# A change to a kernel

A Trainium2 kernel in Tile. Each change is traced through the code before it is run; then its result is given, and at the end why.

## The inputs

From the reference program:

~~~python
D_MODEL = 2048
BATCH = 1
SEQ = 512
DEPTH = 1
HEAD_DIM = 64
A_Q_HEADS = 12
A_KV_HEADS = 4
A_GROUP = A_Q_HEADS // A_KV_HEADS
WINDOW = 128
BLOCK = 128
B_HEADS = 12
C_HEADS = 4
C_HEAD_DIM = 128
MEM_TOKENS = 256
N_BRANCHES = 3
A_WIDTH = A_Q_HEADS * HEAD_DIM
A_KV_WIDTH = A_KV_HEADS * HEAD_DIM
B_WIDTH = B_HEADS * HEAD_DIM
C_WIDTH = C_HEADS * C_HEAD_DIM
EPS = 1e-6
NEG = -1e30
IN_SIZES = (A_WIDTH, A_KV_WIDTH, A_KV_WIDTH, A_WIDTH,
            B_WIDTH, B_WIDTH, B_WIDTH, B_WIDTH, B_HEADS,
            C_WIDTH, C_WIDTH,
            N_BRANCHES * D_MODEL)
IN_WIDTH = sum(IN_SIZES)
IN_OFFSETS = tuple(int(o) for o in np.cumsum(IN_SIZES)[:-1])
kernel_name = "hybrid_swa_fox_memory_gated_block"
_drawn_inputs = setup_inputs
def setup_inputs(seed: int = 0) -> dict:
    key = jax.random.key(seed)
    ks = jax.random.split(key, 20)
    f32 = jnp.float32
    nrm = lambda k, shape: jax.random.normal(k, shape, f32)
    return {
        "x": nrm(ks[0], (BATCH, SEQ, D_MODEL)),
        "mem": nrm(ks[1], (BATCH, MEM_TOKENS, D_MODEL)),
        "norm_gain": 1.0 + 0.02 * nrm(ks[2], (DEPTH, D_MODEL)),
        "mem_norm_gain": 1.0 + 0.02 * nrm(ks[3], (DEPTH, D_MODEL)),
        "w_in": nrm(ks[4], (DEPTH, D_MODEL, IN_WIDTH)) * D_MODEL ** -0.5,
        "b_forget": 3.0 + 0.5 * nrm(ks[5], (DEPTH, B_HEADS)),
        "q_gain_a": 1.0 + 0.02 * nrm(ks[6], (DEPTH, HEAD_DIM)),
        "k_gain_a": 1.0 + 0.02 * nrm(ks[7], (DEPTH, HEAD_DIM)),
        "sinks_a": 0.5 * nrm(ks[8], (DEPTH, A_Q_HEADS)),
        "q_gain_b": 1.0 + 0.02 * nrm(ks[9], (DEPTH, HEAD_DIM)),
        "k_gain_b": 1.0 + 0.02 * nrm(ks[10], (DEPTH, HEAD_DIM)),
        "q_gain_c": 1.0 + 0.02 * nrm(ks[11], (DEPTH, C_HEAD_DIM)),
        "k_gain_c": 1.0 + 0.02 * nrm(ks[12], (DEPTH, C_HEAD_DIM)),
        "w_mem_kv": nrm(ks[13], (DEPTH, D_MODEL, 2 * C_WIDTH)) * D_MODEL ** -0.5,
        "w_branch_a": nrm(ks[14], (DEPTH, A_WIDTH, D_MODEL)) * A_WIDTH ** -0.5,
        "w_branch_b": nrm(ks[15], (DEPTH, B_WIDTH, D_MODEL)) * B_WIDTH ** -0.5,
        "w_branch_c": nrm(ks[16], (DEPTH, C_WIDTH, D_MODEL)) * C_WIDTH ** -0.5,
        "w_out": nrm(ks[17], (DEPTH, D_MODEL, D_MODEL)) * D_MODEL ** -0.5,
    }
def setup_inputs(seed=0):
    import zlib
    import numpy as np
    out = dict(_drawn_inputs(seed))
    spreads = {}
    factors = {'norm_gain': 8.0,
     'mem_norm_gain': 8.0,
     'b_forget': 2.972,
     'q_gain_a': 8.0,
     'k_gain_a': 8.0,
     'sinks_a': 200.0,
     'q_gain_b': 8.0,
     'k_gain_b': 8.0,
     'q_gain_c': 8.0,
     'k_gain_c': 8.0}
    for name, (base, spread) in spreads.items():
        noise = np.random.default_rng([zlib.crc32(name.encode()), seed]).standard_normal(out[name].shape)
        drawn = base * np.exp(spread * noise) if base else spread * noise
        out[name] = __import__('jax').numpy.asarray(drawn.astype(out[name].dtype))
    for name, factor in factors.items():
        out[name] = (out[name] * factor).astype(out[name].dtype)
    return out
~~~

## The kernel

This version passes the check below. Parts that the changes do not touch are left out, as marked.

~~~python
import heapq
import itertools
from contextlib import ExitStack
import numpy as np
import concourse.bass as bass
import concourse.tile as tile
from concourse import mybir
from concourse._compat import with_exitstack
from concourse.masks import make_identity
F32 = mybir.dt.float32
F32R = mybir.dt.float32r
AF = mybir.ActivationFunctionType
# ... lines 13 to 15 left out
P = 128
D = 2048
S = 512
M = 256
KT = D // P
NT = S // P
EPS = 1e-6
NEG = -1e30
QA, KA, VA, ZA = 0, 768, 1024, 1280
QB, KB, VB, ZB, FB = 2048, 2816, 3584, 4352, 5120
QC, ZC, GATE = 5132, 5644, 6156
UK = 2
# ... lines 28 to 34 stand in the diff
@with_exitstack
def tile_hybrid_block(ctx, tc, xT, x, memT, mem, ng, mng, w_in, b_forget, gqa, gka, sinks, gqb, gkb, gqc, gkc,
                      w_mem, w_a, w_b, w_c, w_out, relm, out):
# ... lines 38 to 47 stand in the diff
    cp.tile([P, 96], F32, name="lead")
    ident = cp.tile([P, P], F32, name="ident")
# ... lines 50 to 57 stand in the diff
    mngt = cp.tile([P, KT], F32, name="mngt")
    ac.dma_start(out=ngt, in_=ng)
    gains = {}
    mhalf = cp.tile([P, 8], F32, name="mhalf")
    po.memset(mhalf, -0.5)
    ac.activation(relt[:, :8], mhalf, AF.Exp)
    def late_constants():
        sy.dma_start(out=mngt, in_=mng)
        sy.dma_start(out=bfor, in_=b_forget.partition_broadcast(P))
        sy.dma_start(out=nsink, in_=sinks.partition_broadcast(P))
        later(20, lambda: po.tensor_scalar(nsink, nsink, -1.0, None, op0=ALU.mult))
        sy.dma_start(out=relt, in_=relm)
# ... lines 70 to 85 left out
    ysd = {n: nc.dram_tensor(f"ys_{n}", (k * P, S), F32, kind="Internal").ap() for n, k in (("A", 6), ("B", 6), ("C", 4))}
    gdr = [nc.dram_tensor(f"gates_{i}", (S, D), F32, kind="Internal").ap() for i in range(3)]
    ytd = nc.dram_tensor("y_T", (D, S), F32, kind="Internal").ap()
    cnt = [0]
    agenda, seq = [], itertools.count()
    clock = [0.0]
    def at_slot(t, f):
        heapq.heappush(agenda, (t, next(seq), f))
    def later(dt, f):
        at_slot(clock[0] + dt, f)
    def tick():
        clock[0] += 0.5
        while agenda and agenda[0][0] <= clock[0]:
            heapq.heappop(agenda)[2]()
        for c in list(chains):
            c.advance()
    def flush():
# ... lines 103 to 109 stand in the diff
            free[n] += 1
    class Chain:
        def __init__(self, base, steps):
            self.base = base
            self.steps = list(steps)
            chains.append(self)
        def advance(self):
            while self.steps and self.base + self.steps[0][0] <= clock[0]:
                o, takes, f = self.steps[0]
                if any(free[n] < takes.count(n) for n in takes):
                    self.base = clock[0] + 0.5 - o
                    return
                for n in takes:
                    free[n] -= 1
                self.steps.pop(0)
# ... lines 125 to 136 stand in the diff
                src = w[r0:r0 + 2 * P, c0:c0 + cn].rearrange("(k p) n -> p k n", p=P)
            else:
# ... lines 139 to 148 stand in the diff
            if cnt[0] < 2:
                low()
            else:
                later(0.5 + 0.5 * i, low)
            res.append((hi, lo, n))
        return res
    def psum_pj(name):
        return ps.tile([P, 512], F32, tag="pj", bufs=4, name=name)
# ... lines 157 to 169 stand in the diff
                name, segs, kind, act, evac, pre, u, nu, banks = self.units[j]
                if pre is not None and kind != "mem":
# ... lines 172 to 185 stand in the diff
            last = u == nu - 1
            if kind == "mem":
                work = [(2 * c + t, c, 0, t) for c in range(2) for t in range(2)]
            elif last:
                work = [(b, k, k, b) for b in range(4) for k in range(UK)]
            else:
                work = [(b, k, k, b) for k in range(UK) for b in range(4)]
# ... lines 193 to 197 left out
            fresh = set(banks) if u == 0 else set()
            seqs = []
            for b, w, k, t in work:
                hi, lo, n = ws[w]
# ... lines 202 to 211 left out
            done = 0
# ... lines 213 to 226 left out
    tokp = tok.__enter__()
    early = tc.tile_pool(name="early", bufs=1)
    earlyp = early.__enter__()
    acc = earlyp.tile([P, UK, S], F32, name="acc")
    def x_part(u, t, k):
        g = ngt[:, u * UK + k:u * UK + k + 1]
        ac.activation(ah[u][:, k, :], t[:, k, :], AF.Copy, scale=g)
        return lambda: ve.scalar_tensor_tensor(out=al[u][:, k, :], in0=t[:, k, :], scalar=g, in1=f32(ah[u][:, k, :]),
# ... lines 235 to 249 stand in the diff
            low()
            res.append((hi, lo, n))
        later(1, lambda: ac.activation(acc, t, AF.Square))
        return res
    def load_x(u):
        if u == 0:
            return
        t = earlyp.tile([P, UK, S], F32, tag="xraw", bufs=3, name=f"xraw{u}")
        sy.dma_start(out=t, in_=xT[u * UK * P:(u + 1) * UK * P, :].rearrange("(k p) n -> p k n", p=P))
# ... lines 259 to 287 left out
        def load(t, c):
            r = earlyp.tile([P, 1024], F32, tag="xtok", bufs=2, name=f"xt{t}{c}")
            sy.dma_start(out=r, in_=mem[t * P:(t + 1) * P, c * 1024:(c + 1) * 1024])
            later(10, lambda: ac.activation(r, r, AF.Square, accum_out=ss[:, t, c:c + 1]))
# ... lines 292 to 301 left out
    def normalise(t, nh, hd, name, wait, bare=None):
# ... lines 303 to 319 left out
        later(wait + 3, scale)
    toks = {}
    klt, kcnt = [], [0]
    def evac_qk(key, tag, n, hd, bufs, scale=rstd, nt=NT, after=None, wait=0.5):
        nh = n // hd
        state = {}
        def f(b, pb, c0=0):
            if after is not None:
                after(b, pb)
            if b == 0:
                state["t"] = tokp.tile([P, nt, n], F32, tag=tag, bufs=bufs, name=f"t_{key}")
            t = state["t"]
            if scale is None:
                ac.copy(t[:, b, :], pb[:, c0:c0 + n])
            else:
                ac.activation(t[:, b, :], pb[:, c0:c0 + n], AF.Copy, scale=scale[:, b:b + 1])
            normalise(t[:, b, :], nh, hd, f"{key}{b}", wait, b if scale is None else None)
            if b == nt - 1:
                toks[key] = t
        return f
    def evac_v(key, nh):
        state = {}
        def f(b, pb, c0=0):
            if b == 0:
                state["v"] = tokp.tile([P, NT, nh, P], F32R, tag="V", bufs=1, name=f"V_{key}")
            v = state["v"]
            n = nh * 64
            src = pb[:, c0:c0 + n].rearrange("p (h d) -> p h d", d=64)
            ac.activation(v[:, b, :, 0:64], src, AF.Copy, scale=rstd[:, b:b + 1])
            ve.scalar_tensor_tensor(out=v[:, b, :, 64:128], in0=src, scalar=rstd[:, b:b + 1],
                                    in1=f32(v[:, b, :, 0:64]), op0=ALU.mult, op1=ALU.subtract)
            if b == NT - 1:
                toks[key] = v
# ... lines 353 to 355 left out
        ve.scalar_tensor_tensor(out=fl[:, b, :], in0=pb[:, 384:396], scalar=rstd[:, b:b + 1], in1=bfor,
                                op0=ALU.mult, op1=ALU.add)
# ... lines 358 to 387 left out
        rows = earlyp.tile([12, S], F32, name="f_rows")
# ... lines 389 to 392 left out
        ve.tensor_tensor_scan(cr, rows, zero, 0.0, op0=ALU.add, op1=ALU.add)
        sy.dma_start(out=cdram, in_=cr)
# ... lines 395 to 404 left out
    at = Attn()
    def tbank(name):
        return ps.tile([P, 512], F32, tag="T", bufs=2, name=name)
    def sbank(name):
        return ps.tile([P, 512], F32, tag="S", bufs=2, name=name)
    def avbank(name):
        return ps.tile([P, 512], F32, tag="T", bufs=2, name=name)
# ... lines 412 to 433 left out
    def split(dst_hi, dst_lo, src):
        ac.copy(dst_hi, src)
        def low():
            ve.tensor_tensor(dst_lo, src, f32(dst_hi), op=ALU.subtract)
            release("T")
        later(0.5, low)
    def pv_out(av, dst, half, name):
        def copy():
            tmp = tokp.tile([P, 512], F32, tag="sc", bufs=2, name=name)
            ac.copy(tmp[0:64, :], av[64:128, :])
            later(1, lambda: add(tmp))
        def add(tmp):
            ve.tensor_tensor(dst, av[0:64, :], tmp[0:64, :], op=ALU.add)
            release("T")
        later(0.5, copy)
# ... lines 449 to 455 left out
    def head_B(h, kv):
# ... lines 457 to 475 left out
        def sb(i):
            n = (i + 1) * P
            bi = at.p.tile([P, S], F32, tag="bias", bufs=2, name=f"biB{h}_{i}")
# ... lines 479 to 482 left out
        def s2(g):
            p = s["p"]
            if g == 0:
                s["hi"] = at.p.tile([P, 1280], F32R, tag="PH", bufs=1, name=f"phB{h}")
                s["lo"] = at.p.tile([P, 1280], F32R, tag="PL", bufs=1, name=f"plB{h}")
# ... lines 488 to 495 left out
            split(s["hi"][:, o:o + n], s["lo"][:, o:o + n], tb[:, :n])
        def s3():
            q, kh, kl, v, hv, cb = kv()
            av = avbank(f"avB{h}")
            for j in range(NT):
                n = S - j * P
# ... lines 502 to 508 stand in the diff
        steps = [(o[2], ["bias"], lambda: sb(0)), (o[3], ["bias"], lambda: sb(1)), (o[4], ["P"], lambda: s1(0)),
                 (o[5], [], lambda: s1(1)), (o[6], ["bias"], lambda: sb(2)), (o[7], ["bias"], lambda: sb(3)),
                 (o[8], [], lambda: s1(2)), (o[9], [], lambda: (s1(3), done())),
                 (o[10], ["T", "PT"], lambda: s2(0)), (o[11], ["T"], lambda: s2(1)),
                 (o[12], ["T"], lambda: (s2(2), release("P"))), (o[13], ["T"], lambda: (s3(), release("PT")))]
        return steps
    slopes = np.exp2((np.float32(-8.0) * np.arange(1, 13, dtype=np.float32) / np.float32(12)).astype(np.float32)).astype(np.float32)
    def head_A(h, kv):
        s = {}
        def s1(pr):
            q, kh, kl, v, hv = kv()
            if pr == 0:
                bi = s["bi"] = at.p.tile([P, S], F32, tag="bias", bufs=2, name=f"biA{h}")
                po.tensor_scalar(bi[:, :256], relt, -float(slopes[h]), None, op0=ALU.mult)
                p = at.p.tile([P, 1280], F32, tag="P", bufs=2, name=f"pA{h}")
# ... lines 524 to 526 left out
            bi, den, pv = s["bi"], s["den"], s["p"]
# ... lines 528 to 539 left out
        def s2(g):
            pv = s["p"]
            if g == 0:
                s["hi"] = at.p.tile([P, 1280], F32R, tag="PH", bufs=1, name=f"phA{h}")
                s["lo"] = at.p.tile([P, 1280], F32R, tag="PL", bufs=1, name=f"plA{h}")
# ... lines 545 to 553 left out
            split(s["hi"][:, o:o + c], s["lo"][:, o:o + c], tb[:, :c])
        def s3():
            q, kh, kl, v, hv = kv()
            av = avbank(f"avA{h}")
            for j in (0, 2, 1, 3):
                n = 256 if j < 3 else 128
# ... lines 560 to 566 stand in the diff
        return [(o[2], ["P", "bias"], lambda: s1(0)), (o[3], [], lambda: (s1(1), done())), (o[4], ["T", "PT"], lambda: s2(0)),
                (o[5], ["T"], lambda: (s2(1), release("P"))), (o[6], ["T"], lambda: (s3(), release("PT")))]
    def head_C(h, kv):
        s = {}
        def s1(pr):
            qh, ql, kh, kl, vh, vl = kv()
            if pr == 0:
                p = at.p.tile([P, 1280], F32, tag="P", bufs=2, name=f"pC{h}")
# ... lines 575 to 586 left out
            for i in (2 * pr, 2 * pr + 1):
                later(0.5, lambda i=i: ac.activation(pv[:, i, :], sb[:, i % 2, :], AF.Exp, bias=nm[:, i % 2:i % 2 + 1],
                                                     scale=1.0, accum_out=den[:, i:i + 1]))
                later(2, lambda i=i: scaled(pv[:, i, :], den, i))
        def s2(j):
            pv = s["p"]
            if j == 0:
                s["hi"] = at.p.tile([P, 1280], F32R, tag="PH", bufs=1, name=f"phC{h}")
                s["lo"] = at.p.tile([P, 1280], F32R, tag="PL", bufs=1, name=f"plC{h}")
# ... lines 596 to 599 left out
        def s3():
            qh, ql, kh, kl, vh, vl = kv()
            av = avbank(f"avC{h}")
            c = slice(h * P, (h + 1) * P)
            n = 0
            for j in range(2):
                ph, pl = s["hi"][:, j * S:(j + 1) * S], s["lo"][:, j * S:(j + 1) * S]
# ... lines 607 to 613 stand in the diff
                    sy.dma_start(out=ysd["C"][h * P:(h + 1) * P, :], in_=y)
                later(1, mul)
            else:
                later(1, lambda: ac.copy(y, av))
            later(1, lambda: release("T"))
        def done():
# ... lines 620 to 625 left out
        for base, steps in zip(bases, heads, strict=True):
            Chain(t0 + base, steps)
    def heads_B(part):
        cache = {}
        def prep(pr, which):
            if which == "q":
                cb = at.p.tile([P, 2, S], F32, tag="cb", bufs=2, name=f"cb{part}{pr}")
# ... lines 633 to 636 left out
            src = toks[f"{which}B{part}"]
# ... lines 638 to 693 left out
    def two(f, g, split_at):
        def e(b, pb):
            f(b, pb, 0)
            g(b, pb, split_at)
        return e
    def b_chunks(part):
        c = part * 384
        st.add(f"qB{part}", [(w_in, QB + c, 384)], "tok", act_x, KT,
               evac_qk(f"qB{part}", "tq", 384, 64, 2, **({} if part else {"scale": None, "wait": 12})),
               None if part else load_x)
        segs = [(w_in, KB + c, 384)] + ([] if part else [(w_in, FB, 12)])
# ... lines 705 to 710 left out
    for part in range(2):
# ... lines 712 to 723 left out
        sy.dma_start(out=tv, in_=memT[u * UK * P:(u + 1) * UK * P, :].rearrange("(k p) n -> p k n", p=P))
# ... lines 725 to 737 left out
    ev_mk = evac_qk("mk", "tk", 512, 128, 1, scale=mrstd, nt=2, wait=3)
# ... lines 739 to 748 left out
        ve.scalar_tensor_tensor(out=v[:, 1, t, :], in0=pb, scalar=mrstd[:, t:t + 1], in1=f32(v[:, 0, t, :]),
                                op0=ALU.mult, op1=ALU.subtract)
# ... lines 751 to 753 left out
    zorder = (("B", 0), ("B", 2), ("B", 4), ("C", 0), ("A", 0), ("A", 2), ("A", 4), ("C", 2))
    zcol = {"A": ZA, "B": ZB, "C": ZC}
    ahead = {("C", 0)}
    def evac_z(c):
        state, fin, mul = {}, [], []
# ... lines 759 to 767 stand in the diff
            if e == 0:
                return
            if not pre:
                later(0.5, lambda: ve.tensor_tensor(y, y, z, op=ALU.mult))
            fin.append(lambda: ac.activation(z, y if pre else z, AF.Sigmoid))
            def last():
                ve.tensor_tensor(y, y, z, op=ALU.mult)
                if not pre:
                    sy.dma_start(out=ysd[br][i * P:(i + 2) * P, :].rearrange("(k p) n -> p k n", p=P), in_=y)
            mul.append(last)
            if b == 3:
                later(1, lambda: [g() for g in fin])
                later(4, mul[0])
                later(5, mul[1])
        return f
    def add_z(c):
        segs = [(w_in, zcol[br] + i * P, 2 * P) for br, i in zorder[2 * c:2 * c + 2]]
# ... lines 785 to 791 left out
    n_pm = len(st.units)
    for c in range(2, 4):
        add_z(c)
    n_p5 = len(st.units)
    gp = []
    NP = KT // 2
# ... lines 798 to 919 stand in the diff
                for h in range(2):
                    sy.dma_start(out=result(h, t), in_=seeds[tiles_of(t)[h], c:c + 1024].rearrange("p (a n) -> p a n", a=2))
                    seen.update({(h, t, 0), (h, t, 1)})
        def ev(m, t, o):
# ... lines 924 to 949 stand in the diff
            def fin():
                for h, r in enumerate((r0, r1)):
                    ac.activation(r, r, AF.Sigmoid)
# ... lines 953 to 961 stand in the diff
    n_gates = len(late.units)
# ... lines 963 to 979 stand in the diff
            self.cg, self.bi, self.p, self.banks, self.g = cg, bi, p, banks, g
# ... lines 981 to 999 stand in the diff
            first, last = self.p == 0, self.p == npair - 1
            if first:
                for b in range(4):
                    tag = "pj" if ucnt[0] % 2 == 0 else ("T", "T", "S", "S")[b]
                    self.banks[b] = ps.tile([P, 512], F32, tag=tag, bufs=4 if tag == "pj" else 2, name=f"u{br}{self.cg}_{b}")
                self.banks["tag"] = "pj" if ucnt[0] % 2 == 0 else "T"
                ucnt[0] += 1
            count = [0]
# ... lines 1008 to 1022 stand in the diff
            ve.tensor_tensor(g, o, g, op=ALU.mult)
# ... lines 1024 to 1029 stand in the diff
            banks = []
            for j in range(2):
                bank = ps.tile([P, 512], F32, tag=tag, bufs=4 if tag == "pj" else 2, name=f"yt{u}_{j}")
                for b in range(4):
# ... lines 1034 to 1044 stand in the diff
    for cg in range(4):
        for bi, (br, w, npair, gi, base) in enumerate(BR):
            banks, g = {}, {}
            for p in range(npair):
                late.units.append(Branch(cg, bi, p, banks, g))
    n_branch = len(late.units)
    def outputs(cpair):
        c = cpair * 1024
        cols = slice(c, c + 1024)
# ... lines 1054 to 1062 stand in the diff
        for k in range(lo, hi):
            st.run(k)
    manual = tc.manual_schedule(engines={mybir.EngineType.PE, mybir.EngineType.DVE, mybir.EngineType.Activation, mybir.EngineType.Pool})
    manual.__enter__()
    wz = earlyp.tile([P, S], F32R, name="wz")
    ve.memset(rstdb, 0.0)
    ve.tensor_copy(wz, rstdb)
    wb = tbank("warm_up")
    for _ in range(5):
# ... lines 1072 to 1080 left out
    atp = tc.tile_pool(name="at", bufs=1)
    at.p = atp.__enter__()
    for e in range(2):
        kt = at.p.tile([P, S], F32R, name=f"kl{e}", tag=f"kl{e}")
        po.memset(f32(kt[64:128, :]), 0.0)
        klt.append(kt)
    plan(BASES_B[0], heads_B(0))
    run(n_p1, n_p2)
    plan(BASES_B[1], heads_B(1))
    run(n_p2, n_p3)
# ... lines 1091 to 1109 stand in the diff
_NAMES = ["xT", "x", "memT", "mem", "ng", "mng", "w_in", "b_forget", "gqa", "gka", "sinks", "gqb", "gkb", "gqc", "gkc",
          "w_mem", "w_a", "w_b", "w_c", "w_out", "relm"]
def kernel(**inputs):
    import concourse.bacc as bacc
# ... lines 1114 to 1119 left out
    vals = {
        "xT": xi.T, "x": xi, "memT": mi.T, "mem": mi,
        "ng": layer("norm_gain").reshape(KT, P).T, "mng": layer("mem_norm_gain").reshape(KT, P).T,
        "w_in": layer("w_in"), "b_forget": layer("b_forget").reshape(1, 12), "sinks": layer("sinks_a").reshape(1, 12),
        "gqa": layer("q_gain_a").reshape(64, 1), "gka": layer("k_gain_a").reshape(64, 1),
        "gqb": layer("q_gain_b").reshape(64, 1), "gkb": layer("k_gain_b").reshape(64, 1),
        "gqc": layer("q_gain_c").reshape(128, 1), "gkc": layer("k_gain_c").reshape(128, 1),
# ... lines 1127 to 1133 stand in the diff
        arrays[f"in_{n}_dram"] = a
        args[n] = nc.dram_tensor(f"in_{n}_dram", a.shape, mybir.dt.from_np(a.dtype), kind="ExternalInput").ap()
    out = nc.dram_tensor("out_0_dram", (S, D), F32, kind="ExternalOutput").ap()
    with tile.TileContext(nc) as tc:
        tile_hybrid_block(tc, *[args[n] for n in _NAMES], out)
    r = run_bass_kernel_spmd(nc, [arrays], core_ids=[0])
    return r.results[0]["out_0_dram"].reshape(1, S, D)
~~~

## The check

Each version is built for the chip and then run in the instruction-level simulator with its race detector on. The run must end, and the outputs must be finite and agree with the reference within bounds. A version can fail by a data race, a semaphore race, a deadlock, NaN or inf, wrong values, a read of memory that it has not written, or a refusal by the build. The simulator fills memory that was never written with NaN and refuses most reads of bytes that still belong to an earlier tile. Tile gives a tile its slot at its first write; tiles of one tag take their slots in the order in which the code first writes them, while other ready work may be reordered; a deadlock over slots is found when the kernel is built.

## Change 1, to the kernel above

~~~diff
--- before.py
+++ after.py
@@ -28,7 +28,7 @@
 BOFF = (0, 512, 1024, 896)
 BASES_B = ((15, 24, 35.5, 46, 54, 70.5), (15, 24, 34.5, 47, 58, 71.5))
 BASES_A = (12, 19, 23.5, 37.5, 43, 48.5, 52, 69.5, 73.5, 78.5, 83, 89)
-BASES_C = (12, 22, 38, 48)
+BASES_C = (10, 18, 26, 34)
 STEPS_B = (-11, -8, -4, -2, 0, 1, 1.5, 2.5, 3, 5, 12, 12.5, 14, 15.5)
 STEPS_A = (-6, -5, 0, -1.5, 6.5, 8, 11)
 STEPS_C = (-7, -5, 0.5, 1, 6.5, 8, 11)
@@ -38,10 +38,8 @@
     nc = tc.nc
     ve, ac, po, pe, sy = nc.vector, nc.scalar, nc.gpsimd, nc.tensor, nc.sync
     cp = ctx.enter_context(tc.tile_pool(name="cp", bufs=1))
-    ypp = tc.tile_pool(name="yp", bufs=1)
-    yp = ypp.__enter__()
-    wpp = tc.tile_pool(name="wp", bufs=2)
-    wp = wpp.__enter__()
+    yp = ctx.enter_context(tc.tile_pool(name="yp", bufs=1))
+    wp = ctx.enter_context(tc.tile_pool(name="wp", bufs=2))
     ps = ctx.enter_context(tc.tile_pool(name="ps", bufs=1, space=PSUM))
     def f32(ap):
         return ap.bitcast(F32)
@@ -50,8 +48,11 @@
     make_identity(nc, ident)
     ah = [cp.tile([P, UK, S], F32R, name=f"ah{i}", tag=f"ah{i}") for i in range(KT // UK)]
     al = [cp.tile([P, UK, S], F32R, name=f"al{i}", tag=f"al{i}") for i in range(KT // UK)]
-    ys = {"B": yp.tile([P, 6, S], F32, name="ysB"), "A": yp.tile([P, 6, S], F32, name="ysA"),
-          "C": yp.tile([P, 4, S], F32, name="ysC")}
+    def y_pair(n, name):
+        return yp.tile([P, 2, S], F32, tag=f"ys{n}", name=name)
+    ys = {br: [y_pair(n + i, f"ys{br}{i}") for i in range(k)] for br, n, k in (("B", 0, 3), ("A", 3, 3), ("C", 6, 2))}
+    def ysv(br, i):
+        return ys[br][i // 2][:, i % 2, :]
     rstdb = cp.tile([P, S], F32, name="rstdb")
     relt = cp.tile([P, 256], F32, name="relt")
     ngt = cp.tile([P, KT], F32, name="ngt")
@@ -103,7 +104,7 @@
         assert not chains
         while agenda:
             heapq.heappop(agenda)[2]()
-    chains = []
+    chains, chain_end = [], [0.0]
     free = {"T": 2, "P": 2, "PT": 1, "Q": 3, "KH": 3, "KL": 2, "bias": 2, "cb": 2}
     def release(*names):
         for n in names:
@@ -125,12 +126,12 @@
                 f()
             if not self.steps:
                 chains.remove(self)
+                chain_end[0] = clock[0]
+    def w_tile(which, dtype=F32R):
+        return wp.tile([P, 2, 512], dtype, tag=f"w{which}", name=f"w{which}{cnt[0]}")
     def weights(r0, segs, rows):
         cnt[0] += 1
-        if not rows and cnt[0] % 2:
-            raw = at.p.tile([P, 2, 512], F32, tag="cb", bufs=2, name=f"raw{cnt[0]}")
-        else:
-            raw = wp.tile([P, 2, 512], F32, tag="raw", name=f"raw{cnt[0]}")
+        raw = w_tile("a", F32)
         n = 0
         for w, c0, cn in segs:
             if rows:
@@ -139,10 +140,12 @@
                 src = w[r0:r0 + P, c0:c0 + 2 * cn].rearrange("p (k n) -> p k n", n=cn)
             sy.dma_start(out=raw[:, :, n:n + cn], in_=src)
             n += cn
+        return raw, n
+    def w_split(raw, n):
+        h, l = w_tile("b"), w_tile("c")
         res = []
         for i in range(2):
-            hi = wp.tile([P, 512], F32R, tag="whi", bufs=4, name=f"whi{cnt[0]}_{i}")
-            lo = wp.tile([P, 512], F32R, tag="wlo", bufs=4, name=f"wlo{cnt[0]}_{i}")
+            hi, lo = h[:, i, :], l[:, i, :]
             ac.copy(hi[:, :n], raw[:, i, :n])
             def low(i=i, hi=hi, lo=lo):
                 ve.tensor_sub(lo[:, :n], raw[:, i, :n], f32(hi[:, :n]))
@@ -157,13 +160,19 @@
     class Stream:
         def __init__(self):
             self.units = []
+            self.fetched = 0
             self.next_load = 0
-            self.loaded = {}
+            self.raw, self.loaded = {}, {}
         def add(self, name, segs, kind, act, nkt, evac, pre=None):
             banks = {}
             nu = nkt if kind == "mem" else nkt // UK
             for u in range(nu):
                 self.units.append((name, segs, kind, act, evac, pre, u, nu, banks))
+        def fetch(self, i):
+            while self.fetched <= min(i, len(self.units) - 1):
+                name, segs, kind, act, evac, pre, u, nu, banks = self.units[self.fetched]
+                self.raw[self.fetched] = weights(u * P if kind == "mem" else u * UK * P, segs, kind != "mem")
+                self.fetched += 1
         def load(self, i):
             while self.next_load <= min(i, len(self.units) - 1):
                 j = self.next_load
@@ -172,14 +181,17 @@
                     pre(u)
                 if j == 0:
                     self.loaded[j] = first_unit(segs)
-                elif kind == "mem":
-                    self.loaded[j] = weights(u * P, segs, False)
-                    pre(u)
+                    self.fetched = 1
                 else:
-                    self.loaded[j] = weights(u * UK * P, segs, True)
+                    self.fetch(j)
+                    self.loaded[j] = w_split(*self.raw.pop(j))
+                    if kind == "mem":
+                        pre(u)
                 self.next_load += 1
         def run(self, i):
             self.load(i + 1)
+            if i >= 8:
+                self.fetch(i + 2)
             name, segs, kind, act, evac, pre, u, nu, banks = self.units[i]
             ws = self.loaded.pop(i)
             xh, xl = act(u)
@@ -235,15 +247,14 @@
                                                op0=ALU.mult, op1=ALU.subtract)
     def first_unit(segs):
         (w, c0, n), = segs
-        raw = wp.tile([P, 2, 512], F32, tag="raw", name="raw0")
+        raw, h, l = w_tile("a", F32), w_tile("b"), w_tile("c")
         t = earlyp.tile([P, UK, S], F32, tag="xraw", bufs=3, name="xraw0")
         res = []
         for k in range(UK):
             sy.dma_start(out=t[:, k, :], in_=xT[k * P:(k + 1) * P, :])
             sy.dma_start(out=raw[:, k, :n], in_=w[k * P:(k + 1) * P, c0:c0 + n])
         for k in range(UK):
-            hi = wp.tile([P, 512], F32R, tag="whi", bufs=4, name=f"whi0_{k}")
-            lo = wp.tile([P, 512], F32R, tag="wlo", bufs=4, name=f"wlo0_{k}")
+            hi, lo = h[:, k, :], l[:, k, :]
             low = x_part(0, t, k)
             ve.tensor_copy(hi[:, :n], raw[:, k, :n])
             ve.tensor_sub(lo[:, :n], raw[:, k, :n], f32(hi[:, :n]))
@@ -502,7 +513,7 @@
                 for w, t in enumerate((s["hi"], s["lo"])):
                     pe.matmul(av[:, j * P:], v[:, j, hv, :], t[:, BOFF[j]:BOFF[j] + n],
                               start=(j == 0 and w == 0), stop=(j == NT - 1 and w == 1))
-            pv_out(av, ys["B"][(h % 2) * 64:(h % 2) * 64 + 64, h // 2, :], h % 2, f"avsB{h}")
+            pv_out(av, ysv("B", h // 2)[(h % 2) * 64:(h % 2) * 64 + 64, :], h % 2, f"avsB{h}")
         def done():
             release("Q", "KH", "KL", *(["cb"] if h % 2 else []))
         o = STEPS_B
@@ -560,7 +571,7 @@
                 for w, t in enumerate((s["hi"], s["lo"])):
                     pe.matmul(av[:, j * P:j * P + n], v[:, j, hv, :], t[:, j * 256:j * 256 + n],
                               start=(j == 0 and w == 0), stop=(j == 3 and w == 1))
-            pv_out(av, ys["A"][(h % 2) * 64:(h % 2) * 64 + 64, h // 2, :], h % 2, f"avsA{h}")
+            pv_out(av, ysv("A", h // 2)[(h % 2) * 64:(h % 2) * 64 + 64, :], h % 2, f"avsA{h}")
         def done():
             release("Q", "bias", *(["KH", "KL"] if h % 3 == 2 else []))
         o = STEPS_A
@@ -607,7 +618,7 @@
                 for a, m in ((vh[:, j, c], ph), (vh[:, j, c], pl), (vl[:, j, c], ph)):
                     pe.matmul(av, a, m, start=(n == 0), stop=(n == 5))
                     n += 1
-            y = ys["C"][:, h, :]
+            y = ysv("C", h)
             if ("C", h - h % 2) in ahead:
                 def mul():
                     ve.tensor_tensor(y, av, y, op=ALU.mult)
@@ -759,9 +770,10 @@
         def f(b, pb):
             br, i = zorder[2 * c + b // 2]
             e = b % 2
-            y = ys[br][:, i:i + 2, :]
+            y = ys[br][i // 2]
             if e == 0:
-                state[b] = at.p.tile([P, 2, S], F32, tag="cb", bufs=2, name=f"z{br}{i}")
+                state[b] = (at.p.tile([P, 2, S], F32, tag="cb", bufs=2, name=f"z{br}{i}") if c < 3
+                            else y_pair(b // 2, f"z{br}{i}"))
             z = state[b - e]
             pre = (br, i) in ahead
             ve.tensor_tensor(y[:, e, :] if pre else z[:, e, :], pb, rstdb, op=ALU.mult)
@@ -798,122 +810,147 @@
     b_hi, b_lo = {}, {}
     a_hi, a_lo = {}, {}
     FIRST = (("M4", 2, 1), ("M7", 1, 2), ("M1", 0, 3))
-    SECOND = (("M3", 0, 2), ("M2", 3, 1), ("M5", 2, 3), ("M6", 1, 0))
+    SECOND = (("M2", 3, 1), ("M3", 0, 2), ("M6", 1, 0), ("M5", 2, 3))
     GOES = {"M1": ((0, 0, 1), (1, 1, 1)), "M4": ((0, 0, 1), (1, 0, 1)), "M7": ((0, 0, 1),), "M2": ((1, 0, 1), (1, 1, -1)),
-            "M3": ((0, 1, 1), (1, 1, 1)), "M5": ((0, 0, 1), (0, 1, -1)), "M6": ((1, 1, 1),)}
+            "M3": ((0, 1, 1), (1, 1, 1)), "M5": ((0, 0, -1), (0, 1, 1)), "M6": ((1, 1, 1),)}
     def tiles_of(t):
         return slice(t * P, (t + 1) * P), slice(2 * P + t * P, 2 * P + (t + 1) * P)
-    def source(u, dram, norm, name):
-        xs = gp[0].tile([P, 2, S], F32, tag="xs", bufs=2, name=f"xs{name}{u}")
+    ring = {"xs": 0, "R": 0}
+    def xs_tile(name, places=(3, 4)):
+        ring["xs"] += 1
+        return y_pair(places[ring["xs"] % len(places)], f"{name}_{ring['xs']}")
+    def r_tile(name):
+        ring["R"] += 1
+        return y_pair((0, 1, 2, 6)[ring["R"] % 4], f"{name}_{ring['R']}")
+    def source(u, dram, name, *places):
+        xs = xs_tile(name, *places)
         sy.dma_start(out=xs, in_=dram[u * 2 * P:(u + 1) * 2 * P, :].rearrange("(k p) n -> p k n", p=P))
-        if norm:
-            for k in range(2):
-                ve.scalar_tensor_tensor(out=xs[:, k, :], in0=xs[:, k, :], scalar=ngt[:, 2 * u + k:2 * u + k + 1],
-                                        in1=rstdb, op0=ALU.mult, op1=ALU.mult)
         return xs
+    def blocks(xs):
+        return xs.rearrange("p k (t n) -> p (k t) n", t=2)
+    def parts(hi, lo, src, dt=0.5):
+        ac.copy(hi, src)
+        later(dt, lambda: ve.tensor_tensor(lo, src, f32(hi), op=ALU.subtract))
+    def b_tiles(u, name):
+        b_hi[u] = gp[0].tile([P, 3, 256], F32R, tag=f"bh{u}", name=f"bh{name}{u}")
+        b_lo[u] = gp[0].tile([P, 3, 256], F32R, tag=f"bl{u}", name=f"bl{name}{u}")
+        return b_hi[u], b_lo[u]
+    def a_tiles(u, name):
+        a_hi[u] = cp.tile([P, 4, 256], F32R, tag=f"ah{u}", name=f"ch{name}{u}")
+        a_lo[u] = cp.tile([P, 4, 256], F32R, tag=f"al{u}", name=f"cl{name}{u}")
+        return a_hi[u], a_lo[u]
     def combine_first(u, xs, name):
-        po.tensor_tensor(xs[:, :, 0:256], xs[:, :, 0:256], xs[:, 1:2, 256:512].to_broadcast([P, 2, 256]), op=ALU.subtract)
-        h = gp[0].tile([P, 3, 256], F32R, tag=f"bh{u}", name=f"bh{name}{u}")
-        l = gp[0].tile([P, 3, 256], F32R, tag=f"bl{u}", name=f"bl{name}{u}")
-        s1 = xs[:, 1, :].rearrange("p (k n) -> p k n", k=2)
-        ac.copy(h[:, 1:3, :], s1)
-        ac.copy(h[:, 0, :], xs[:, 0, 0:256])
-        ve.tensor_tensor(l[:, 1:3, :], s1, f32(h[:, 1:3, :]), op=ALU.subtract)
-        ve.tensor_tensor(l[:, 0, :], xs[:, 0, 0:256], f32(h[:, 0, :]), op=ALU.subtract)
-        b_hi[u], b_lo[u] = h, l
+        b = blocks(xs)
+        h, l = b_tiles(u, name)
+        parts(h[:, 2, :], l[:, 2, :], b[:, 3, :])
+        po.tensor_tensor(b[:, 0:3:2, :], b[:, 0:3:2, :], b[:, 3:4, :].to_broadcast([P, 2, 256]), op=ALU.subtract)
+        later(0.5, lambda: parts(h[:, 0:2, :], l[:, 0:2, :], b[:, 0:3:2, :]))
     def combine_second(u, xs, name):
-        po.tensor_tensor(xs[:, 1, :], xs[:, 0, :], xs[:, 1, :], op=ALU.subtract)
-        po.tensor_tensor(xs[:, 0, 256:512], xs[:, 0, 256:512], xs[:, 0, 0:256], op=ALU.subtract)
-        h = cp.tile([P, 4, 256], F32R, tag=f"ah{u}", name=f"sh{name}{u}")
-        l = cp.tile([P, 4, 256], F32R, tag=f"al{u}", name=f"sl{name}{u}")
-        s = xs.rearrange("p k (t n) -> p (k t) n", t=2)
-        ac.copy(h, s)
-        ve.tensor_tensor(l, s, f32(h), op=ALU.subtract)
-        a_hi[u], a_lo[u] = h, l
+        b = blocks(xs)
+        h, l = a_tiles(u, name)
+        po.tensor_tensor(b[:, 3, :], b[:, 1, :], b[:, 3, :], op=ALU.subtract)
+        po.tensor_tensor(b[:, 1:3, :], b[:, 1:3, :], b[:, 0:1, :].to_broadcast([P, 2, 256]), op=ALU.subtract)
+        later(1, lambda: parts(h, l, b, 1))
+    def combine_both(u, xs, name):
+        b = blocks(xs)
+        bh, bl = b_tiles(u, name)
+        h, l = a_tiles(u, name)
+        def one():
+            po.tensor_tensor(b[:, 0:3, :], b[:, 0:3, :], b[:, 3:4, :].to_broadcast([P, 3, 256]), op=ALU.subtract)
+        def two():
+            parts(bh[:, 0:2, :], bl[:, 0:2, :], b[:, 0:3:2, :])
+            parts(h[:, 3, :], l[:, 3, :], b[:, 1, :])
+        def three():
+            po.tensor_tensor(b[:, 1:3, :], b[:, 1:3, :], b[:, 0:1, :].to_broadcast([P, 2, 256]), op=ALU.subtract)
+        parts(h[:, 0, :], l[:, 0, :], b[:, 0, :])
+        parts(bh[:, 2, :], bl[:, 2, :], b[:, 3, :])
+        later(0.5, one)
+        later(2, two)
+        later(3, three)
+        later(4, lambda: parts(h[:, 1:3, :], l[:, 1:3, :], b[:, 1:3, :]))
     class Late:
         def __init__(self):
             self.units = []
-            self.loaded = 0
-            self.ready = 0
-        def load(self, i):
-            while self.loaded <= min(i, len(self.units) - 1):
-                self.units[self.loaded].load()
-                self.loaded += 1
-        def prepare(self, i):
-            while self.ready <= min(i, len(self.units) - 1):
-                self.units[self.ready].prepare()
-                self.ready += 1
+            self.done = {"load": 0, "sums": 0, "split": 0}
+        def step(self, what, i):
+            while self.done[what] <= min(i, len(self.units) - 1):
+                getattr(self.units[self.done[what]], what)()
+                self.done[what] += 1
         def run(self, lo, hi):
             for i in range(lo, hi):
-                self.load(i + 2)
-                self.prepare(i + 1)
+                self.step("load", i + 3)
+                self.step("sums", i + 2)
+                self.step("split", i + 1)
                 self.units[i].run()
     late = Late()
     wcnt = [0]
     def raw_tile():
         wcnt[0] += 1
         return gp[0].tile([P, 4, 512], F32, tag="raw", bufs=3, name=f"rawl{wcnt[0]}")
-    def w_parts(raw, a, n):
-        hi = gp[0].tile([P, 4, 512], F32R, tag="wh", bufs=2, name=f"whl{wcnt[0]}")
-        lo = gp[0].tile([P, 4, 512], F32R, tag="wl", bufs=2, name=f"wll{wcnt[0]}")
-        ac.copy(hi[:, a:a + n, :], raw[:, a:a + n, :])
-        def low():
-            ve.tensor_tensor(lo[:, a:a + n, :], raw[:, a:a + n, :], f32(hi[:, a:a + n, :]), op=ALU.subtract)
-        if late.ready == 0:
-            low()
-        else:
-            later(1, low)
-        return hi, lo
+    def halves():
+        n = wcnt[0]
+        return ((w_tile("a"), w_tile("c")), (w_tile("b"), gp[0].tile([P, 2, 512], F32R, tag="wd", bufs=2, name=f"wd{n}")))
     def mm(count, *args, **kw):
         pe.matmul(*args, **kw)
         count[0] += 1
         if count[0] % 3 == 0:
             tick()
     class Product:
-        def __init__(self, w, c, u, second, banks, done, pre=None):
-            self.w, self.c, self.u, self.second, self.banks, self.done, self.pre = w, c, u, second, banks, done, pre
+        def __init__(self, dram, c, u, second, banks, done, pre=None):
+            self.dram, self.c, self.u, self.second, self.banks, self.done, self.pre = dram, c, u, second, banks, done, pre
         def load(self):
-            w, c, k = self.w, self.c, 2 * self.u * P
-            self.raw = raw = raw_tile()
+            w, c, k = self.dram, self.c, 2 * self.u * P
             if self.pre is not None:
                 self.pre(self.u)
+            self.raw = raw = raw_tile()
             if self.second:
                 sy.dma_start(out=raw[:, 1:3, :], in_=w[k:k + P, c:c + 1024].rearrange("p (a n) -> p a n", a=2))
                 sy.dma_start(out=raw[:, 3, :], in_=w[k + P:k + 2 * P, c + 512:c + 1024])
-                po.tensor_tensor(raw[:, 0:3:2, :], raw[:, 1:3, :], raw[:, 2:4, :], op=ALU.add)
             else:
                 sy.dma_start(out=raw[:, 0:3:2, :], in_=w[k + P:k + 2 * P, c:c + 1024].rearrange("p (a n) -> p a n", a=2))
                 sy.dma_start(out=raw[:, 1, :], in_=w[k:k + P, c:c + 512])
-        def prepare(self):
+        def sums(self):
             raw = self.raw
-            if not self.second:
+            if self.second:
+                po.tensor_tensor(raw[:, 0:3:2, :], raw[:, 1:3, :], raw[:, 2:4, :], op=ALU.add)
+            else:
                 ve.tensor_tensor(raw[:, 3, :], raw[:, 1, :], raw[:, 2, :], op=ALU.subtract)
                 po.tensor_tensor(raw[:, 1:3, :], raw[:, 1:3, :], raw[:, 0:1, :].to_broadcast([P, 2, 512]), op=ALU.add)
-            self.hi, self.lo = w_parts(raw, *((0, 4) if self.second else (1, 3)))
+        def split(self):
+            self.w = {}
+            order = SECOND if self.second else FIRST
+            for n, (hi, lo) in enumerate(halves()):
+                some = [wa for m, xa, wa in order[2 * n:2 * n + 2]]
+                step = some[-1] - some[0]
+                src = self.raw[:, some[0]:some[-1] + 1:step or 1, :]
+                k = len(some)
+                ac.copy(hi[:, :k, :], src)
+                later(0.5 + 0.5 * n, lambda hi=hi, lo=lo, src=src, k=k: ve.tensor_tensor(
+                    lo[:, :k, :], src, f32(hi[:, :k, :]), op=ALU.subtract))
+                for i, wa in enumerate(some):
+                    self.w[wa] = (hi[:, i, :], lo[:, i, :])
         def run(self):
             u = self.u
             xh, xl = (a_hi[u], a_lo[u]) if self.second else (b_hi[u], b_lo[u])
             count = [0]
-            for t in range(2):
-                for n, (m, xa, wa) in enumerate(SECOND if self.second else FIRST):
+            for m, xa, wa in (SECOND if self.second else FIRST):
+                hi, lo = self.w[wa]
+                for t in range(2):
                     if u == 0:
-                        if self.second:
-                            tag = "pj" if t == 0 else ("S", "S", "T", "T")[n]
-                        else:
-                            tag = "pj" if t == 0 or n == 0 else "S"
+                        tag = {"M2": "T", "M1": "S", "M5": "S"}.get(m, "pj")
                         self.banks[m, t] = ps.tile([P, 512], F32, tag=tag, bufs=4 if tag == "pj" else 2,
                                                    name=f"{m}_{wcnt[0]}_{t}")
                     o = self.banks[m, t]
                     c = slice(t * P, (t + 1) * P)
-                    for i, (x, w) in enumerate(((xh, self.hi), (xh, self.lo), (xl, self.hi))):
-                        mm(count, o, x[:, xa, c], w[:, wa, :], start=(u == 0 and i == 0), stop=(u == NP - 1 and i == 2))
+                    for i, (x, w) in enumerate(((xh, hi), (xl, hi), (xh, lo))):
+                        mm(count, o, x[:, xa, c], w, start=(u == 0 and i == 0), stop=(u == NP - 1 and i == 2))
                     if u == NP - 1:
                         self.done(m, t, o)
-    def strassen(w, c, pre_first, pre_second, finish, swap=False, seeds=None):
+    def strassen(w, c, pre_first, finish, swap=False, seeds=None):
         R, seen = {}, set()
         def result(h, t):
             if (h, t) not in R:
-                R[h, t] = gp[0].tile([P, 2, 512], F32, tag="R", bufs=4, name=f"R{wcnt[0]}_{h}{t}")
+                R[h, t] = r_tile("R")
             return R[h, t]
         def seed():
             for t in range(2):
@@ -924,26 +961,38 @@
             for h, col, sign in GOES[m]:
                 r = result(h, t)[:, col, :]
                 if (h, t, col) not in seen:
-                    assert sign > 0
                     seen.add((h, t, col))
-                    ac.copy(r, o)
-                elif sign > 0:
-                    ve.tensor_tensor(r, o, r, op=ALU.add)
+                    if sign > 0:
+                        ac.copy(r, o)
+                    else:
+                        ac.activation(r, o, AF.Copy, scale=-1.0)
                 else:
-                    ve.tensor_tensor(r, r, o, op=ALU.subtract)
-            if m == ("M1" if swap else "M6"):
+                    ve.tensor_tensor(r, r, o, op=ALU.add if sign > 0 else ALU.subtract)
+            if m == ("M1" if swap else "M5"):
                 finish(t, R[0, t], R[1, t])
         first, second = {}, {}
         for g in ((True, False) if swap else (False, True)):
             for u in range(NP):
-                pre = pre_second if g else pre_first
+                pre = None if g else pre_first
                 if seeds is not None and u == 4 and not g:
-                    pre = lambda u, f=pre: ((f(u) if f is not None else None), seed())
+                    def pre(u, f=pre):
+                        if f is not None:
+                            f(u)
+                        seed()
                 late.units.append(Product(w, c, u, g, second if g else first, ev, pre))
-    def pre_x(combine):
-        def f(u):
-            combine(u, source(u, xT, True, combine.__name__[8]), "x")
-        return f
+    def plan_x():
+        def one(u):
+            xs = source(u, xT, "x", (3, 4, 6))
+            def norm():
+                for k in range(2):
+                    ve.scalar_tensor_tensor(out=xs[:, k, :], in0=xs[:, k, :], scalar=ngt[:, 2 * u + k:2 * u + k + 1],
+                                            in1=rstdb, op0=ALU.mult, op1=ALU.mult)
+            later(3.5, norm)
+            later(4.5, lambda: combine_both(u, xs, "x"))
+        for u in range(NP):
+            later(3 * u, lambda u=u: one(u))
+        for dt, what, i in ((4, "load", 0), (5, "load", 1), (7, "load", 2), (8, "sums", 0), (10, "sums", 1)):
+            later(dt, lambda what=what, i=i: late.step(what, i))
     def gates(gi, cpair):
         c = cpair * 1024
         def finish(t, r0, r1):
@@ -953,9 +1002,7 @@
                     rows = tiles_of(t)[h]
                     ac.dma_start(out=gdr[gi][rows, c:c + 1024].rearrange("p (a n) -> p a n", a=2), in_=r)
             later(1.5, fin)
-        fresh = not late.units
-        strassen(w_in, GATE + gi * D + c, pre_x(combine_first) if fresh else None,
-                 pre_x(combine_second) if fresh else None, finish, swap=len(late.units) == 10 * NP)
+        strassen(w_in, GATE + gi * D + c, None, finish, swap=len(late.units) == 10 * NP)
     for gi in (1, 0, 2):
         for cpair in range(2):
             gates(gi, cpair)
@@ -963,17 +1010,20 @@
     BR = (("B", w_b, 3, 1, 0), ("A", w_a, 3, 0, 3), ("C", w_c, 2, 2, 6))
     y_split = {}
     y_acc = {}
-    def split_ys():
+    def plan_ys():
+        def one(br, p, q):
+            xs = source(p, ysd[br], f"y{br}")
+            def two():
+                h = cp.tile([P, UK, S], F32R, tag=f"ah{q}", name=f"ysh{q}")
+                l = cp.tile([P, UK, S], F32R, tag=f"al{q}", name=f"ysl{q}")
+                parts(h, l, xs, 1)
+                y_split[q] = (h, l)
+            later(3, two)
+        n = 0
         for br, w, npair, gi, base in BR:
             for p in range(npair):
-                def one(br=br, p=p, q=base + p):
-                    xs = source(p, ysd[br], False, f"y{br}")
-                    h = cp.tile([P, UK, S], F32R, tag=f"ah{q}", name=f"ysh{q}")
-                    l = cp.tile([P, UK, S], F32R, tag=f"al{q}", name=f"ysl{q}")
-                    ac.copy(h, xs)
-                    later(1, lambda: ve.tensor_tensor(l, xs, f32(h), op=ALU.subtract))
-                    y_split[q] = (h, l)
-                yield one
+                later(2.5 * n, lambda br=br, p=p, q=base + p: one(br, p, q))
+                n += 1
     ucnt = [0]
     class Branch:
         def __init__(self, cg, bi, p, banks, g):
@@ -981,19 +1031,21 @@
         def load(self):
             br, w, npair, gi, base = BR[self.bi]
             self.raw = raw_tile()
-            sy.dma_start(out=self.raw[:, 0:2, :], in_=w[self.p * 2 * P:(self.p + 1) * 2 * P, self.cg * 512:(self.cg + 1) * 512]
+            sy.dma_start(out=self.raw[:, 0:2, :],
+                         in_=w[self.p * 2 * P:(self.p + 1) * 2 * P, self.cg * 512:(self.cg + 1) * 512]
                          .rearrange("(k p) n -> p k n", p=P))
-        def gate(self):
+        def sums(self):
+            pass
+        def split(self):
             br, w, npair, gi, base = BR[self.bi]
+            (self.hi, self.lo), _ = halves()
+            parts(self.hi, self.lo, self.raw[:, 0:2, :], 1)
             if self.p == 0:
                 for i in range(2):
-                    t = gp[0].tile([P, 2, 512], F32, tag="R", bufs=4, name=f"g{br}{self.cg}_{i}")
+                    t = r_tile(f"g{br}")
                     sy.dma_start(out=t, in_=gdr[gi][i * 2 * P:(i + 1) * 2 * P, self.cg * 512:(self.cg + 1) * 512]
                                  .rearrange("(b p) n -> p b n", p=P))
                     self.g[2 * i], self.g[2 * i + 1] = t[:, 0, :], t[:, 1, :]
-        def prepare(self):
-            self.hi, self.lo = w_parts(self.raw, 0, 2)
-            self.gate()
         def run(self):
             br, w, npair, gi, base = BR[self.bi]
             xh, xl = y_split[base + self.p]
@@ -1008,15 +1060,19 @@
             for b in range(4):
                 c = slice(b * P, (b + 1) * P)
                 for k in range(2):
-                    for i, (x, wt) in enumerate(((xh, self.hi), (xh, self.lo), (xl, self.hi))):
+                    for i, (x, wt) in enumerate(((xh, self.hi), (xl, self.hi), (xh, self.lo))):
                         mm(count, self.banks[b], x[:, k, c], wt[:, k, :], start=(first and k == 0 and i == 0),
                            stop=(last and k == 1 and i == 2))
                 if last:
                     self.evac(b)
+            if self.cg == 3 and last and self.bi < 2:
+                plan_y(self.bi)
         def evac(self, b):
             o, g = self.banks[b], self.g[b]
             if self.bi == 0:
-                y_acc[b] = gp[0].tile([P, 512], F32, tag="y", bufs=4, name=f"y{self.cg}{b}")
+                if b % 2 == 0:
+                    y_acc["t"] = y_pair(5 + b, f"y{self.cg}{b}")
+                y_acc[b] = y_acc["t"][:, b % 2, :]
                 ve.tensor_tensor(y_acc[b], o, g, op=ALU.mult)
                 return
             y = y_acc[b]
@@ -1024,6 +1080,12 @@
             (ve if self.bi == 2 else po).tensor_tensor(y, y, g, op=ALU.add)
             if self.bi == 2 and b == 3:
                 flip(self.cg, dict(y_acc), self.banks["tag"])
+    def plan_y(part):
+        def one(u):
+            xs = source(u, ytd, "t")
+            later(2.5, lambda: combine_second(u, xs, "y"))
+        for n in range(3):
+            later(2.5 * n, lambda u=3 * part + n: one(u))
     def flip(cg, y, tag):
         def pair(q):
             u = 2 * cg + q
@@ -1034,11 +1096,14 @@
                     pe.transpose(bank[:, b * P:(b + 1) * P], y[b][:, (2 * q + j) * P:(2 * q + j + 1) * P], ident)
                 banks.append(bank)
             def out():
-                xs = gp[0].tile([P, 2, S], F32, tag="xs", bufs=2, name=f"yT{u}")
+                xs = xs_tile(f"yT{u}")
                 for j in range(2):
                     ac.copy(xs[:, j, :], banks[j])
+                if cg == 3:
+                    combine_both(u, xs, "y")
+                    return
                 sy.dma_start(out=ytd[u * 2 * P:(u + 1) * 2 * P, :].rearrange("(k p) n -> p k n", p=P), in_=xs)
-                combine_first(u, xs, "y")
+                later(2, lambda: combine_first(u, xs, "y"))
             later(0.5, out)
         later(1.5, lambda: pair(0))
         later(4, lambda: pair(1))
@@ -1054,9 +1119,7 @@
         def finish(t, r0, r1):
             for h, r in enumerate((r0, r1)):
                 (ac if h else sy).dma_start(out=out[tiles_of(t)[h], cols].rearrange("p (a n) -> p a n", a=2), in_=r)
-        def pre(u):
-            combine_second(u, source(u, ytd, False, "t"), "y")
-        strassen(w_out, c, pre if cpair == 0 else None, None, finish, seeds=x)
+        strassen(w_out, c, None, finish, seeds=x)
     for cpair in range(2):
         outputs(cpair)
     def run(lo, hi):
@@ -1091,19 +1154,20 @@
     plan(BASES_A, heads_A())
     run(n_p3, n_pm)
     plan(BASES_C, heads_C())
-    run(n_pm, n_p5)
-    flush()
+    k = n_pm
+    while k < n_p5 and (chains or k < n_pm + 10 or clock[0] < chain_end[0] + 1.5):
+        run(k, k + 1)
+        k += 1
     atp.__exit__(None, None, None)
     tok.__exit__(None, None, None)
-    wpp.__exit__(None, None, None)
-    ypp.__exit__(None, None, None)
     with tc.tile_pool(name="gp", bufs=1) as pool:
         gp.append(pool)
-        late.load(2)
-        late.prepare(0)
+        plan_x()
+        run(k, n_p5 - 1)
+        later(1.5, lambda: late.step("split", 0))
+        run(n_p5 - 1, n_p5)
         late.run(0, n_gates - 8)
-        for n, one in enumerate(split_ys()):
-            later(3 * n, one)
+        plan_ys()
         late.run(n_gates - 8, len(late.units))
         flush()
         manual.__exit__(None, None, None)
@@ -1127,7 +1191,7 @@
         "w_mem": layer("w_mem_kv"), "w_a": layer("w_branch_a"), "w_b": layer("w_branch_b"), "w_c": layer("w_branch_c"),
         "w_out": layer("w_out"), "relm": relm,
     }
-    nc = bacc.Bacc("TRN2", target_bir_lowering=False, num_devices=1)
+    nc = bacc.Bacc("TRN2", target_bir_lowering=False, num_devices=1, dynamic_dma_scratch_size=1024)
     arrays, args = {}, {}
     for n in _NAMES:
         a = np.ascontiguousarray(vals[n])
~~~

### Trace

1. Hunks in order.
- `BASES_C` becomes (10, 18, 26, 34).
- `yp` and `wp` stay open to the end. Branch outputs become eight pair tiles, tags `ys0` to `ys7`.
- `chain_end` is added. Weight tiles become tags `wa`, `wb`, `wc`, two slots each, with fetch divided from split. `Stream.fetch` runs two units ahead from unit 8. `first_unit` uses the same tags.
- Heads write through `ysv`. The last z chunk takes tags `ys0` and `ys1`.
- Strassen: a new `SECOND` order, the M5 signs, `combine_both`, the `ys` tags for sources and results, and split steps load, sums, split.
- `plan_x`, `plan_ys` and `plan_y` pace the sources by clock. The flush before the last pools goes. The DMA scratch is set to 1024.

2. Algebra first. Blocks are b0=A00, b1=A10, b2=A01, b3=A11. The old second form held A00-A01 at index 2. The new one does b3=b1-b3, then `b[:, 1:3]` minus b0, giving A10-A00, A01-A00 and A10-A11. Only index 2 flips. M5 alone uses it (xa=2), and `"M5": ((0, 0, -1), (0, 1, 1))` flips both signs. Output (0,0): M4+M7+M1 gives A00B00+A01B10+(A01-A00)B11, and subtracting the new M5 leaves A00B00+A01B10. Correct.

3. `combine_both`: A00 and A11 are copied first. Their `lo` parts are queued at +0.5 ahead of `one` at +0.5, and the heap breaks the tie by `seq`, so they read unmodified data. `one` gives A00-A11, A10-A11, A01-A11. `two` stores b0 and b2 in `bh`, and b1 in index 3. Its `lo` parts come at +2.5 and `three` at +3. `three` subtracts b0: (A10-A11)-(A00-A11)=A10-A00, and A01-A00. Both match step 2.

4. Does the weight split pick the right blocks? SECOND: n=0 has wa 1,2, slice 1:3:1. n=1 has wa 0,3, step 3, slice 0:4:3. FIRST: wa 1,2, then wa 3 with step 0 replaced by 1. The dictionary is keyed by wa and `run` reads it by wa. Nothing is misplaced.

5. First visits with a negative sign: in the swapped product M2 reaches (1,1) first with -1, and M5 reaches (0,0). `ac.activation(r, o, AF.Copy, scale=-1.0)` reads PSUM and writes SBUF, legal for ScalarE. `finish` fires on M5, last in SECOND, or on M1, last in FIRST when swapped. Both results of t are complete then.

6. PSUM tags: FIRST takes pj for M4 and M7 (4) and S for M1 (2). SECOND takes T for M2, pj for M3 and M6, S for M5. pj 4, S 2, T 2 are the slot counts, eight banks. Each earlier bank is evacuated by `done` before the next group's first matmul.

7. Weight slots in the stream: at run i, `load(i+1)` splits raw i+1, then `fetch(i+2)` takes the other `wa` slot; two raws live. `wb` and `wc` hold i and i+1. At the handover, late split 0 takes one slot while stream unit 15 of the tail holds the other; split 1 follows at late unit 0. In `Branch`, the `wb` and `wd` tiles from `halves()` are never written, so they take no slot. `raw` has three slots: load(i+3) needs the slot of raw i, whose split ran in the unit before.

8. Removed flush. Ticks inside the stream stand in left-out lines; late units tick once per 3 of 24 matmuls, 4 clock units. Taking the stream as equal, chains end near 34+11=45, so the loop leaves at about unit 12 (48). Could an attention tile be used after its pool closes? The z tiles of c=2 finish 5 after unit 8, about 37, before unit 10. The c=3 z tiles come from `yp`. The chain tail uses `ys` and PSUM, within 1 to 1.5, which `chain_end[0] + 1.5` covers.

9. Plan timing with 4 units left: `sums` 0 at +8, split 0 at 12+1.5=13.5. `b_hi[u]` is whole at 3u+7, needed at 16+4u: u=0 gives 7 against 16, u=7 gives 28 against 44. Overwriting `ah{u}`: the old reader for u=7 ends at 16, the new write is at 25.5; u=4 ends at 4, new at 16.5. With only 3 units left, sums 0 at 8 still precedes split 0 at 9.5.

10. Source slots `ys4`, `ys6`, `ys3`: xs(u) is last read at 3u+9, the very time of the DMA of xs(u+3), whose seq is smaller. Is a slot taken early? The DMA is the new tile's first write and waits for the old tile's release, which depends on every accessor. The remaining reader is a DVE subtraction that does not need that DMA. It closes as a wait, not a cycle. The old occupants ysA1, ysC0 and ysA0 have already been stored.

11. Results use (0, 1, 2, 6). The c=3 z tiles in 0 and 1 end 5 clocks into late; results start at late unit 7. xs u=7 in `ys6` ends near 30, before 44. At unit 95 the branch gate DMAs ask for `ys1` and `ys2` while results still live; they wait for `finish`, which stores on the ACT queue and needs nothing from them.

12. `plan_ys` at unit 88 writes `ah` tags: the last product is swapped, so units 88 to 95 read only `bh`. Its last split is near 21.5, against unit 96 at 32. `plan_y(0)` overwrites `ah0` to `ah2` after B's last use in cg 3, `plan_y(1)` 3 to 5 after A's; 6 and 7 follow C. `ytd` rows u 0 to 5 were stored by cg 0 to 2, the sources read exactly those, and Tile orders the DRAM accesses. `y_acc` sits in `ys5` and `ys7`; its transposes precede the next cg's evac.

13. Earlier C heads: first step at 10-7=3. The lines that add the q units are left out. The C0 gate multiply at +5 after z chunk 1 precedes the head's multiply at 22.

14. Space in the last phase, KiB: `ah`/`al` 64 plus about 5, `yp` 32, `wp` 24, `gp` 48+24+8=80: about 205, the same as the old 69+136. The early pools keep 32+24. The Trainium skill gives 224 active less 16 of scratch, and the scratch shrinks here. No printed DMA is issued from GpSimd, so a small ring is unused. Pool operands are all SBUF.

15. Forecast: no fault follows from the printed lines. The riskiest access is the overwriting of `ah{u}` by `combine_both` while the last z chunk still multiplies; `later(3 * u, ...)` with `later(4.5, ...)` keeps it behind. Residual doubt lies in the left-out tick lines and q preparation.

Verdict before the run: it passes the check (chance of passing: 76 in 100).

### Result

The version passed the check. It also gave the right result on a Trainium2 chip.

## Why change 1 passed

A near version read memory that it had not written, or went out of bounds:

~~~text
RuntimeError: Attempt to read data for sbuf tensor wc127_7101 (id: 874) accessed memory that's potentially conflicting with
  - wc126_6933 (line 130, id: 847)
~~~

From that version to this one (the hunks that bear on the fault; 8 others are left out):

~~~diff
--- before.py
+++ after.py
@@ -1165,5 +1164,7 @@
         gp.append(pool)
         plan_x()
-        run(k, n_p5)
+        run(k, n_p5 - 1)
+        later(1.5, lambda: late.step("split", 0))
+        run(n_p5 - 1, n_p5)
         late.run(0, n_gates - 8)
         plan_ys()
~~~

The weak point is the handover from the weight stream to the late units. `split` only queues its low parts: `later(0.5 + 0.5 * n, ...)`. `Product.run` reads `lo` in its third matmul, and `mm` calls `tick()` only after that matmul. A unit split just before its own run therefore reads `lo` before it is written.

The near version does this. It had no earlier split of unit 0, so `late.run(0, ...)` called `self.step("split", i + 1)`, which split units 0 and 1 and ran unit 0 at once. `halves()` takes its first low tile from `w_tile("c")`. With `cnt[0]` no longer moving, that name likely matches `wc127_7101`, and its slot is the one `wc126_6933` held, as two slots alternate. The message does not say which `wc127` tile is meant.

Here `later(1.5, lambda: late.step("split", 0))`, queued before `run(n_p5 - 1, n_p5)`, puts both subtractions at 2 and 2.5 clocks into the last stream unit. The left-out tick lines set that unit's length, taken as near 4 clocks. `sums` 0, queued at 8 in `plan_x`, comes first if at least two stream units of that length run between `plan_x` and the last one. The rule, a write must precede the read in issue order, comes from the code and the message.

The trace in hindsight. The forecast was right, but its deciding risk was only brushed. Step 7 treated the handover as a slot count and step 9 timed "split 0 at 12+1.5=13.5"; neither asked whether `lo` is written before the third matmul of late unit 0. Step 15 named another access as riskiest.

False: step 8, "3 of 24 matmuls, 4 clock units": a FIRST unit has 18 matmuls, 3 clocks. Step 9, "16+4u" and "44": 16+3u and 37. Step 11, "before 44": 37. Step 12, "unit 96 at 32": 24. Each inequality still holds.

Steps 8, 9 and 13 rested on left-out tick or q lines. The pass settles those doubts for the simulator, and the chip result was right too.

To carry over. When a loop that splits weights one unit ahead starts right after another loop, check that the first unit's delayed low-part writes are issued before its first matmul that reads them, counting matmuls until the first tick.
